# A change to a kernel

A Trainium2 kernel in Tile. Each change is traced through the code before it is run; then its result is given, and at the end why.

## The inputs

From the reference program:

~~~python
D_MODEL = 2048
BATCH = 1
SEQ = 512
DEPTH = 1
GDN_HEADS = 8
GDN_HEAD_DIM = 128
GDN_CONV = 4
GDN_CHUNK = 64
GDN_QK = GDN_HEADS * GDN_HEAD_DIM
GDN_V = GDN_HEADS * GDN_HEAD_DIM
GDN_CONV_CH = 2 * GDN_QK + GDN_V
MLA_HEADS = 8
QK_NOPE = 128
QK_ROPE = 64
V_HEAD = 128
Q_LORA = 512
KV_LORA = 512
ROPE_THETA = 10000.0
Q_BLOCK = 128
MAX_POS_OFFSET = 1024
MIX_WIDTH = GDN_V + MLA_HEADS * V_HEAD
D_FF = ((8 * D_MODEL + 3 * 256 - 1) // (3 * 256)) * 256
EPS = 1e-6
IN_WIDTH = GDN_CONV_CH + GDN_V + 2 * GDN_HEADS + Q_LORA + KV_LORA + QK_ROPE
IN_SPLITS = (
    GDN_CONV_CH,
    GDN_CONV_CH + GDN_V,
    GDN_CONV_CH + GDN_V + GDN_HEADS,
    GDN_CONV_CH + GDN_V + 2 * GDN_HEADS,
    GDN_CONV_CH + GDN_V + 2 * GDN_HEADS + Q_LORA,
    GDN_CONV_CH + GDN_V + 2 * GDN_HEADS + Q_LORA + KV_LORA,
)
kernel_name = "hymba_gdn_mla_swiglu_layer"
_drawn_inputs = setup_inputs
def setup_inputs(seed: int = 0) -> dict:
    key = jax.random.key(seed)
    ks = jax.random.split(key, 20)
    L = DEPTH
    f32 = jnp.float32
    def nrm(k, shape, fan_in):
        return jax.random.normal(k, shape, f32) * fan_in ** -0.5
    def gain(k, shape):
        return 1.0 + 0.02 * jax.random.normal(k, shape, f32)
    x = jax.random.normal(ks[0], (BATCH, SEQ, D_MODEL), f32)
    offsets = jax.random.randint(ks[1], (BATCH, 1), 0, MAX_POS_OFFSET, dtype=jnp.int32)
    positions = offsets + jnp.arange(SEQ, dtype=jnp.int32)[None, :]
    attn_norm_w = gain(ks[2], (L, D_MODEL))
    w_in = nrm(ks[3], (L, D_MODEL, IN_WIDTH), D_MODEL)
    conv_w = nrm(ks[4], (L, GDN_CONV, GDN_CONV_CH), GDN_CONV)
    a_log = jnp.log(jax.random.uniform(ks[5], (L, GDN_HEADS), f32, 1.0, 16.0))
    dt = jnp.exp(jax.random.uniform(ks[6], (L, GDN_HEADS), f32, math.log(1e-3), math.log(1e-1)))
    dt_bias = dt + jnp.log(-jnp.expm1(-dt))
    gdn_norm_w = gain(ks[7], (L, GDN_HEAD_DIM))
    q_norm_w = gain(ks[8], (L, Q_LORA))
    w_uq = nrm(ks[9], (L, Q_LORA, MLA_HEADS * (QK_NOPE + QK_ROPE)), Q_LORA)
    kv_norm_w = gain(ks[10], (L, KV_LORA))
    w_ukv = nrm(ks[11], (L, KV_LORA, MLA_HEADS * (QK_NOPE + V_HEAD)), KV_LORA)
    mla_out_norm_w = gain(ks[12], (L, V_HEAD))
    w_out = nrm(ks[13], (L, MIX_WIDTH, D_MODEL), MIX_WIDTH)
    ffn_norm_w = gain(ks[14], (L, D_MODEL))
    w_gate = nrm(ks[15], (L, D_MODEL, D_FF), D_MODEL)
    w_up = nrm(ks[16], (L, D_MODEL, D_FF), D_MODEL)
    w_down = nrm(ks[17], (L, D_FF, D_MODEL), D_FF)
    final_norm_w = gain(ks[18], (D_MODEL,))
    return {"x": x, "positions": positions, "attn_norm_w": attn_norm_w, "w_in": w_in,
            "conv_w": conv_w, "a_log": a_log, "dt_bias": dt_bias, "gdn_norm_w": gdn_norm_w,
            "q_norm_w": q_norm_w, "w_uq": w_uq, "kv_norm_w": kv_norm_w, "w_ukv": w_ukv,
            "mla_out_norm_w": mla_out_norm_w, "w_out": w_out, "ffn_norm_w": ffn_norm_w,
            "w_gate": w_gate, "w_up": w_up, "w_down": w_down, "final_norm_w": final_norm_w}
def setup_inputs(seed=0):
    import zlib
    import numpy as np
    out = dict(_drawn_inputs(seed))
    spreads = {}
    factors = {'gdn_norm_w': 7.977,
     'q_norm_w': 5.173,
     'kv_norm_w': 3.342,
     'mla_out_norm_w': 5.109,
     'ffn_norm_w': 4.606,
     'final_norm_w': 2.835}
    for name, (base, spread) in spreads.items():
        noise = np.random.default_rng([zlib.crc32(name.encode()), seed]).standard_normal(out[name].shape)
        drawn = base * np.exp(spread * noise) if base else spread * noise
        out[name] = __import__('jax').numpy.asarray(drawn.astype(out[name].dtype))
    for name, factor in factors.items():
        out[name] = (out[name] * factor).astype(out[name].dtype)
    return out
~~~

## The kernel

This version passes the check below.

~~~python
import math
from contextlib import ExitStack
import numpy as np
import concourse.bass as bass
import concourse.tile as tile
from concourse import mybir
from concourse._compat import with_exitstack
F32 = mybir.dt.float32
F32R = mybir.dt.float32r
I32 = mybir.dt.int32
AF = mybir.ActivationFunctionType
ALU = mybir.AluOpType
AX = mybir.AxisListType
PSUM = bass.MemoryType.PSUM
P = 128
S = 512
D = 2048
NT = S // P
KD = D // P
NH = 8
DFF = 5632
NFF = DFF // P
EPS = 1e-6
ROPE_THETA = 10000.0
IN_W = 5200
BA0 = 4096
CQ0 = 4112
CKV0 = 4624
KR0 = 5136
SCALE = 192.0 ** -0.5
ORDER = "0p01p01p1p"
BASE = 16
NB = P // BASE
LEVELS = (16, 32, 64)
NEG = -1.0e30
C_UP, C_ONE, C_CAUS = (i * P for i in range(3))
C_LV = 3 * P
C_FREQ = C_LV + len(LEVELS) * P
C_SGN = C_FREQ + 1
C_BLK = C_SGN + 1
C_ROW = C_BLK + NB
C_N = C_ROW + BASE
TWO_PI = 2.0 * math.pi
def _pieces():
    out, rest = [], TWO_PI
    for k in range(3):
        e = math.floor(math.log2(rest))
        q = 2.0 ** (e - 8)
        c = math.floor(rest / q) * q
        out.append(c)
        rest -= c
    out.append(float(np.float32(rest)))
    return out
PI_PARTS = _pieces()
def _constants():
    c = np.zeros((P, C_N), np.float32)
    r = np.arange(P)
    c[:, C_UP:C_UP + P] = r[:, None] <= r[None, :]
    c[:, C_ONE:C_ONE + P] = 1.0
    c[:, C_CAUS:C_CAUS + P] = np.where(r[None, :] <= r[:, None], 0.0, NEG)
    c[:, C_BLK:C_BLK + NB] = r[:, None] // BASE == np.arange(NB)[None, :]
    c[:, C_ROW:C_ROW + BASE] = r[:, None] % BASE == np.arange(BASE)[None, :]
    for i, b in enumerate(LEVELS):
        blk = r // b
        m = (blk[:, None] % 2 == 0) & (blk[None, :] == blk[:, None] + 1)
        c[:, C_LV + i * P:C_LV + (i + 1) * P] = m
    half = 32
    inv = np.float32(ROPE_THETA) ** (-np.arange(half, dtype=np.float32) / np.float32(half))
    c[:, C_FREQ] = inv.astype(np.float32)[r % half]
    c[:, C_SGN] = np.where(r % 64 < 32, 1.0, -1.0)
    return c
@with_exitstack
def layer_kernel(ctx: ExitStack, tc: tile.TileContext, x, positions, w_in, a_log, dt_bias, w_uq, w_ukv,
                 w_out, w_gate, w_up, w_down, final_norm_w, first, consts, out):
    nc = tc.nc
    const = ctx.enter_context(tc.tile_pool(name="const", bufs=1))
    wp = ctx.enter_context(tc.tile_pool(name="wp", bufs=3))
    ps = {}
    ps_stack = ctx.enter_context(ExitStack())
    def banks(**tags):
        ps_stack.close()
        ps.clear()
        for tag, n in tags.items():
            ps[tag] = ps_stack.enter_context(tc.tile_pool(name="ps_" + tag, bufs=n, space=PSUM, reuse_waits="tile"))
    def pbank(tag):
        return ps[tag].tile([P, S], F32, name=tag, tag=tag)
    def acc():
        return pbank("acc")
    def bank():
        return pbank("bank")
    banks(acc=4, bank=4)
    def load_w(src, k, n, dst=None):
        raw = wp.tile([P, 1024], F32, name="raw", tag="raw", bufs=2)
        if dst is None:
            hi = wp.tile([P, 1024], F32R, name="whi", tag="whi")
            lo = wp.tile([P, 1024], F32R, name="wlo", tag="wlo")
        else:
            hi, lo = dst
        v = raw[:, :k * n].rearrange("p (k n) -> p k n", k=k)
        off = 0
        for part in (src if isinstance(src, list) else [src]):
            if len(part.shape) == 4:
                w = part.shape[2] * part.shape[3]
                v4 = v[:, :, off:off + w].rearrange("p k (a n) -> p k a n", a=part.shape[2])
                for j in range(k):
                    nc.sync.dma_start(v4[:, j], part[:, j])
            else:
                w = part.shape[2]
                nc.sync.dma_start(v[:, :, off:off + w], part)
            off += w
        nc.scalar.copy(hi[:, :k * n], raw[:, :k * n])
        nc.vector.tensor_tensor(out=lo[:, :k * n], in0=raw[:, :k * n],
                                in1=hi[:, :k * n].bitcast(F32), op=ALU.subtract)
        return (hi[:, :k * n].rearrange("p (k n) -> p k n", k=k),
                lo[:, :k * n].rearrange("p (k n) -> p k n", k=k))
    def mm3(ps, lh, ll, rh, rl, start, stop):
        nc.tensor.matmul(ps, lhsT=lh, rhs=rh, start=start, stop=False)
        nc.tensor.matmul(ps, lhsT=lh, rhs=rl, start=False, stop=False)
        nc.tensor.matmul(ps, lhsT=ll, rhs=rh, start=False, stop=stop)
    def mm(ps, l, r, start=True, stop=True):
        nc.tensor.matmul(ps, lhsT=l, rhs=r, start=start, stop=stop)
    cst = const.tile([P, C_N], F32, name="cst")
    fst = const.tile([P, 3, P], F32, name="fst")
    hn = const.tile([P, 4, NH], F32, name="hn")
    vec = const.tile([P, 2, P], F32, name="vec")
    rbc = const.tile([P, S], F32, name="rbc")
    nhalf = const.tile([P, 8], F32, name="nhalf")
    ident = fst[:, 0, :]
    upper = cst[:, C_UP:C_UP + P]
    ones = cst[:, C_ONE:C_ONE + P]
    causal = cst[:, C_CAUS:C_CAUS + P]
    def over_tiles(ap):
        return ap.rearrange("p (o c) -> p o c", o=1).broadcast_to([P, NT, P])
    def rsq(out_ap, in_ap):
        nc.gpsimd.tensor_tensor(out=out_ap, in0=in_ap, in1=nhalf[:, :in_ap.shape[1]], op=ALU.pow)
    w_in_v = w_in.rearrange("(k p) n -> p k n", p=P)
    w_uq_v = w_uq.rearrange("(k p) (h c) -> p k h c", p=P, c=192)
    w_ukv_v = w_ukv.rearrange("(k p) (h c) -> p k h c", p=P, c=256)
    w_out_v = w_out.rearrange("(k p) n -> p k n", p=P)
    wg_v = w_gate.rearrange("(k p) n -> p k n", p=P)
    wu_v = w_up.rearrange("(k p) n -> p k n", p=P)
    wd_v = w_down.rearrange("(k p) n -> p k n", p=P)
    left = ExitStack()
    ctx.enter_context(left)
    right = ExitStack()
    ctx.enter_context(right)
    def pool(stack, name, bufs=1, side=None):
        return stack.enter_context(tc.tile_pool(name=name, bufs=bufs, side=side, reuse_waits="tile"))
    hT_stack = right.enter_context(ExitStack())
    hpool = pool(hT_stack, "hT", side="right")
    hh = hpool.tile([P, KD, S], F32R, name="hh")
    hl = hpool.tile([P, KD, S], F32R, name="hl")
    xv = x.rearrange("(t p) d -> p t d", p=P)
    ssx = const.tile([P, NT, 4], F32, name="ssx")
    st4 = const.tile([P, 8], F32, name="st4")
    rstd = const.tile([P, NT], F32, name="rstd")
    pre = []
    xin = left.enter_context(ExitStack())
    xp = pool(xin, "xin", bufs=4)
    nc.sync.dma_start(fst, first)
    nc.scalar.dma_start(hn[:, 0, :], a_log.rearrange("(o h) -> o h", o=1).broadcast_to([P, NH]))
    nc.scalar.dma_start(hn[:, 1, :], dt_bias.rearrange("(o h) -> o h", o=1).broadcast_to([P, NH]))
    nc.vector.memset(nhalf, -0.5)
    xc = [xp.tile([P, NT, S], F32, name="xc", tag="xc") for _ in range(4)]
    for c in range(4):
        for o, n in ((0, 256), (256, 256)) if c == 0 else ((0, S),):
            nc.sync.dma_start(xc[c][:, :, o:o + n], xv[:, :, c * S + o:c * S + o + n])
        if c < 3:
            pre.append(load_w(w_in_v[:, 4 * c:4 * c + 4, 0:256], 4, 256))
    nc.sync.dma_start(cst, consts)
    vp = bank()
    nc.tensor.transpose(vp[:, P:P + 42], fst[0:42, 2, :], ident[0:42, 0:42])
    nc.vector.tensor_copy(vec[:, 1, 0:42], vp[:, P:P + 42])
    for k in range(KD):
        c, dk = divmod(k, 4)
        tp = bank()
        for t4 in range(NT):
            nc.tensor.transpose(tp[:, t4 * P:(t4 + 1) * P], xc[c][:, t4, dk * P:(dk + 1) * P], ident)
        wk = vec[:, 1, k:k + 1]
        nc.scalar.mul(hh[:, k, :], tp, wk)
        nc.vector.scalar_tensor_tensor(out=hl[:, k, :], in0=tp, scalar=wk,
                                       in1=hh[:, k, :].bitcast(F32), op0=ALU.mult, op1=ALU.subtract)
    vp = bank()
    nc.tensor.transpose(vp[:, 0:96], fst[0:96, 1, :], ident[0:96, 0:96])
    nc.vector.tensor_copy(vec[:, 0, 0:96], vp[:, 0:96])
    for c in range(4):
        for t4 in range(NT):
            jx = xp.tile([P, S], F32, name="jx", tag="jx", bufs=1)
            nc.scalar.activation(jx, xc[c][:, t4, :], AF.Square, accum_out=ssx[:, t4, c:c + 1])
    nc.vector.tensor_reduce(out=st4[:, 0:4], in_=ssx, op=ALU.add, axis=AX.X)
    nc.vector.tensor_scalar(out=st4[:, 0:4], in0=st4[:, 0:4], scalar1=1.0 / D, scalar2=EPS,
                            op0=ALU.mult, op1=ALU.add)
    rsq(rstd, st4[:, 0:4])
    def rows_of(pl_, col, dst, tag, bufs=1):
        dg = pl_.tile([P, NT, P], F32, name="dg", tag=tag, bufs=bufs)
        rp = bank()
        for t4 in range(NT):
            nc.vector.tensor_scalar(out=dg[:, t4, :], in0=ident, scalar1=col[:, t4:t4 + 1], scalar2=None,
                                    op0=ALU.mult)
            mm(rp[:, t4 * P:(t4 + 1) * P], ones, dg[:, t4, :])
        if dst is not None:
            nc.vector.tensor_copy(dst, rp)
        return rp
    rows_of(xp, rstd, rbc, "dg")
    rstd2 = const.tile([P, NT], F32, name="rstd2")
    nc.vector.tensor_tensor(out=rstd2, in0=rstd, in1=rstd, op=ALU.mult)
    xin.close()
    aw = vec[:, 1, 0:16]
    fw = vec[:, 1, 16:32]
    qw = vec[:, 1, 32:36]
    kvw = vec[:, 1, 36:40]
    gw = vec[:, 1, 40:41]
    mw = vec[:, 1, 41:42]
    mix_stack = left.enter_context(ExitStack())
    mixg = pool(mix_stack, "mixg").tile([P, NH, S], F32, name="mixg")
    mla_left = left.enter_context(ExitStack())
    cp = pool(mla_left, "cp")
    cqh = cp.tile([P, NT, S], F32R, name="cqh")
    cql = cp.tile([P, NT, S], F32R, name="cql")
    cosT = cp.tile([P, S], F32, name="cosT")
    sinT = cp.tile([P, S], F32, name="sinT")
    krh = cp.tile([P, S], F32R, name="krh")
    krl = cp.tile([P, S], F32R, name="krl")
    gd_stack = left.enter_context(ExitStack())
    gd = pool(gd_stack, "gd", bufs=2)
    dram = gd_stack.enter_context(tc.tile_pool(name="dram", bufs=2, space=bass.MemoryType.DRAM))
    def t4view(ap):
        return ap.rearrange("p (t c) -> p t c", t=NT)
    def split(dst_h, dst_l, src, w=None):
        if w is None:
            nc.scalar.copy(dst_h, src)
            nc.vector.tensor_tensor(out=dst_l, in0=src, in1=dst_h.bitcast(F32), op=ALU.subtract)
        else:
            nc.scalar.mul(dst_h, src, w)
            nc.vector.scalar_tensor_tensor(out=dst_l, in0=src, scalar=w, in1=dst_h.bitcast(F32),
                                           op0=ALU.mult, op1=ALU.subtract)
    def rotate(src, dst_h, dst_l, t1, t2):
        nc.vector.tensor_tensor(out=t1, in0=src, in1=cosT, op=ALU.mult)
        for b in range(4):
            o, i = slice(b * 32, b * 32 + 32), slice((b ^ 1) * 32, (b ^ 1) * 32 + 32)
            nc.vector.tensor_tensor(out=t2[o], in0=src[i], in1=sinT[i], op=ALU.mult)
        nc.gpsimd.tensor_tensor(out=t1, in0=t1, in1=t2, op=ALU.add)
        split(dst_h, dst_l, t1)
    def row(name, bufs=2):
        return gd.tile([P, S], F32, name="s_" + name, tag=name, bufs=bufs)
    ba = const.tile([P, NT, 16], F32, name="ba")
    def narrow():
        a = acc()
        for kk in range(2):
            ks = slice(8 * kk, 8 * kk + 8)
            wh, wl = load_w([w_in_v[:, ks, KR0:KR0 + 64], w_in_v[:, ks, BA0:BA0 + 16]], 8, 80)
            for j in range(8):
                k = 8 * kk + j
                mm3(a[0:80, :], wh[:, j, :], wl[:, j, :], hh[:, k, :], hl[:, k, :], k == 0, k == KD - 1)
        n80 = row("es")
        nc.vector.tensor_tensor(out=n80[0:80], in0=a[0:80, :], in1=rbc[0:80], op=ALU.mult)
        tp = bank()
        for t4 in range(NT):
            nc.tensor.transpose(tp[:, t4 * P:t4 * P + 80], n80[0:80, t4 * P:(t4 + 1) * P], ident[0:80, 0:80])
        nc.vector.tensor_copy(ba, t4view(tp)[:, :, 64:80])
        krd = row("R")
        nc.scalar.copy(krd[0:64], n80[0:64])
        nc.scalar.copy(krd[64:128], n80[0:64])
        return krd
    sc = const.tile([P, 10, NT, NH], F32, name="sc")
    ea, tt_, ab, e_, z_, pl, beta, g_, gc, dec = (sc[:, i] for i in range(10))
    egc = const.tile([P, NT, NH], F32, name="egc")
    egl = const.tile([P, NT, NH], F32, name="egl")
    def perhead(row):
        return hn[:, row:row + 1, :].broadcast_to([P, NT, NH])
    gT = gd.tile([40, S], F32R, name="gT", tag="gT", bufs=1)
    sel = const.tile([40, NH], F32R, name="sel")
    def gates():
        bb = ba[:, :, 0:NH]
        aa = ba[:, :, NH:2 * NH]
        nc.scalar.activation(hn[:, 2, :], hn[:, 0, :], AF.Exp)
        nc.scalar.activation(e_, bb, AF.Exp, scale=-1.0)
        nc.vector.tensor_scalar(out=e_, in0=e_, scalar1=1.0, scalar2=None, op0=ALU.add)
        nc.vector.reciprocal(beta, e_)
        nc.vector.tensor_tensor(out=tt_, in0=aa, in1=perhead(1), op=ALU.add)
        nc.scalar.activation(ab, tt_, AF.Abs)
        nc.scalar.activation(ea, ab, AF.Exp, scale=-1.0)
        nc.vector.tensor_scalar(out=z_, in0=ea, scalar1=2.0, scalar2=None, op0=ALU.add)
        nc.vector.reciprocal(pl, z_)
        nc.vector.tensor_tensor(out=ea, in0=ea, in1=pl, op=ALU.mult)
        nc.vector.tensor_tensor(out=z_, in0=ea, in1=ea, op=ALU.mult)
        nc.vector.tensor_scalar(out=pl, in0=z_, scalar1=1.0 / 15.0, scalar2=None, op0=ALU.mult)
        for d in (13.0, 11.0, 9.0, 7.0, 5.0, 3.0):
            nc.vector.scalar_tensor_tensor(out=pl, in0=pl, scalar=1.0 / d, in1=z_, op0=ALU.add, op1=ALU.mult)
        nc.vector.scalar_tensor_tensor(out=pl, in0=pl, scalar=1.0, in1=ea, op0=ALU.add, op1=ALU.mult)
        nc.vector.tensor_scalar(out=tt_, in0=tt_, scalar1=0.0, scalar2=None, op0=ALU.max)
        nc.vector.scalar_tensor_tensor(out=pl, in0=pl, scalar=2.0, in1=tt_, op0=ALU.mult, op1=ALU.add)
        nc.vector.scalar_tensor_tensor(out=g_, in0=pl, scalar=-1.0, in1=perhead(2), op0=ALU.mult, op1=ALU.mult)
        gp = bank()
        gf = g_.rearrange("p t h -> p (t h)")
        n32 = NT * NH
        mm(gp[:, 0:n32], upper, gf)
        mm(gp[:, n32:2 * n32], ones, gf)
        gps = gp[:, 0:n32].rearrange("p (t h) -> p t h", t=NT)
        glp = gp[:, n32:2 * n32].rearrange("p (t h) -> p t h", t=NT)
        nc.vector.tensor_copy(gc, gps)
        nc.scalar.activation(egc, gc, AF.Exp)
        nc.scalar.activation(egl, glp, AF.Exp)
        nc.vector.tensor_tensor(out=dec, in0=glp, in1=gc, op=ALU.subtract)
        nc.scalar.activation(dec, dec, AF.Exp)
        tg = bank()
        for t4 in range(NT):
            nc.tensor.transpose(tg[0:8, t4 * P:(t4 + 1) * P], gc[:, t4, :], ident)
        nc.vector.memset(gT.bitcast(I32), 0)
        nc.scalar.copy(gT[0:8], tg[0:8, :])
        nc.vector.tensor_tensor(out=gT[32:40], in0=tg[0:8, :], in1=gT[0:8].bitcast(F32), op=ALU.subtract)
        nc.vector.tensor_copy(sel, ident[0:40, 0:8])
        nc.vector.tensor_copy(sel[32:40], ident[32:40, 32:40])
    def rotary_tables():
        pos = gd.tile([P, S], I32, name="pos", tag="kbe", bufs=1)
        nc.scalar.dma_start(pos, positions.broadcast_to([P, S]))
        ang = row("kdec", 1)
        nq = row("vb", 1)
        nq_h = row("qe", 1)
        nc.vector.tensor_copy(ang, pos)
        nc.vector.tensor_scalar(out=ang, in0=ang, scalar1=cst[:, C_FREQ:C_FREQ + 1], scalar2=None, op0=ALU.mult)
        m1 = 1.5 * 2.0 ** 23
        m2 = 1.5 * 2.0 ** 34
        nc.vector.tensor_scalar(out=nq, in0=ang, scalar1=1.0 / TWO_PI, scalar2=m1, op0=ALU.mult, op1=ALU.add)
        nc.vector.tensor_scalar(out=nq, in0=nq, scalar1=m1, scalar2=None, op0=ALU.subtract)
        nc.vector.tensor_scalar(out=nq_h, in0=nq, scalar1=m2, scalar2=None, op0=ALU.add)
        nc.vector.tensor_scalar(out=nq_h, in0=nq_h, scalar1=m2, scalar2=None, op0=ALU.subtract)
        nc.vector.tensor_tensor(out=nq, in0=nq, in1=nq_h, op=ALU.subtract)
        for cpart in PI_PARTS:
            for part in (nq_h, nq):
                nc.vector.scalar_tensor_tensor(out=ang, in0=part, scalar=-cpart, in1=ang, op0=ALU.mult, op1=ALU.add)
        nc.vector.tensor_scalar(out=ang, in0=ang, scalar1=3.1415925, scalar2=-3.1415925, op0=ALU.min, op1=ALU.max)
        nc.scalar.activation(cosT, ang, AF.Sin, scale=0.5)
        nc.scalar.activation(sinT, ang, AF.Sin)
        nc.vector.tensor_tensor(out=cosT, in0=cosT, in1=cosT, op=ALU.mult)
        nc.vector.tensor_scalar(out=cosT, in0=cosT, scalar1=-2.0, scalar2=1.0, op0=ALU.mult, op1=ALU.add)
        nc.vector.tensor_scalar(out=sinT, in0=sinT, scalar1=cst[:, C_SGN:C_SGN + 1], scalar2=None, op0=ALU.mult)
    heads = {}
    def project(hp, pre=()):
        heads[hp] = [{"kq": gd.tile([P, 2, S], F32, name="kq", tag="kq")} for _ in range(2)]
        for part in range(4):
            accs = [acc() for _ in range(2)]
            c0 = part * 1024 + hp * 256
            for kk in range(4):
                if part == 0 and kk < len(pre):
                    wh, wl = pre[kk]
                else:
                    wh, wl = load_w(w_in_v[:, 4 * kk:4 * kk + 4, c0:c0 + 256], 4, 256)
                for f in range(2):
                    for j in range(4):
                        k = 4 * kk + j
                        fs = slice(f * P, (f + 1) * P)
                        mm3(accs[f], wh[:, j, fs], wl[:, j, fs], hh[:, k, :], hl[:, k, :], k == 0, k == KD - 1)
            for f in range(2):
                hd = heads[hp][f]
                if part == 3:
                    zt = gd.tile([P, S], F32, name="zt", tag="zt")
                    nc.vector.tensor_tensor(out=zt, in0=accs[f], in1=rbc, op=ALU.mult)
                    nc.scalar.activation(zt, zt, AF.Silu)
                    hd["z"] = zt
                    continue
                ct = part * NH + hp * 2 + f
                u = gd.tile([P, S + 4], F32, name="u", tag="u", bufs=1)
                y = gd.tile([P, S], F32, name="y", tag="y", bufs=1)
                nc.gpsimd.memset(u[:, 0:3], 0.0)
                nc.vector.tensor_tensor(out=u[:, 3:3 + S], in0=accs[f], in1=rbc, op=ALU.mult)
                nc.vector.tensor_scalar(out=y, in0=u[:, 3:3 + S], scalar1=vec[:, 0, 72 + ct:73 + ct],
                                        scalar2=None, op0=ALU.mult)
                for j in (2, 1, 0):
                    nc.vector.scalar_tensor_tensor(out=y, in0=u[:, j:j + S],
                                                   scalar=vec[:, 0, j * 24 + ct:j * 24 + ct + 1], in1=y,
                                                   op0=ALU.mult, op1=ALU.add)
                if part == 2:
                    vt = gd.tile([P, S], F32, name="vt", tag="vt", bufs=3)
                    nc.scalar.activation(vt, y, AF.Silu)
                    hd["v"] = vt
                else:
                    nc.scalar.activation(hd["kq"][:, 1 - part, :], y, AF.Silu)
            yield
    def delta(h):
        hd = heads[h // 2][h % 2]
        kT, qT, vT = hd["kq"][:, 0, :], hd["kq"][:, 1, :], hd["v"]
        def sq(name, bufs=2):
            return gd.tile([P, NT, P], F32, name=name, tag=name, bufs=bufs)
        def small(name, n=NT):
            return gd.tile([P, n], F32, name=name, tag=name)
        junk = gd.tile([P, P], F32, name="junk", tag="junk", bufs=1)
        def transposed(src):
            tp = bank()
            for t4 in range(NT):
                nc.tensor.transpose(tp[:, t4 * P:(t4 + 1) * P], src[:, t4 * P:(t4 + 1) * P], ident)
            return t4view(tp)
        ssk, rk, rk2, s1, s2, s3, ssq = (small(n) for n in ("ssk", "rk", "rk2", "s1", "s2", "s3", "ssq"))
        ktm = transposed(kT)
        for t4 in range(NT):
            nc.scalar.activation(junk, ktm[:, t4, :], AF.Square, accum_out=ssk[:, t4:t4 + 1])
        nc.vector.tensor_scalar(out=ssk, in0=ssk, scalar1=EPS, scalar2=None, op0=ALU.add)
        nc.vector.reciprocal(rk2, ssk)
        nc.vector.tensor_tensor(out=s1, in0=beta[:, :, h], in1=rk2, op=ALU.mult)
        gr = bank()
        mm(gr, sel[:, h:h + 1].broadcast_to([40, P]), gT)
        es, bm = sq("es"), sq("bm", 1)
        nc.vector.tensor_tensor(out=es, in0=t4view(gr), in1=gc[:, :, h:h + 1].broadcast_to([P, NT, P]),
                                op=ALU.subtract)
        nc.scalar.activation(es, es, AF.Abs)
        nc.scalar.activation(es, es, AF.Exp, scale=-1.0)
        qe = gd.tile([P, S], F32, name="qe", tag="qe", bufs=1)
        nc.scalar.activation(qe, gr, AF.Exp)
        for tp in range(2):
            kk = bank()
            kv = kk.rearrange("p (t a c) -> p t a c", t=2, a=2)
            for j in range(2):
                sl = slice((2 * tp + j) * P, (2 * tp + j + 1) * P)
                mm(kv[:, j], kT[:, sl], hd["kq"][:, :, sl])
            for j in range(2):
                t4 = 2 * tp + j
                nc.vector.scalar_tensor_tensor(out=bm[:, t4, :], in0=kv[:, j, 0, :], scalar=s1[:, t4:t4 + 1],
                                               in1=es[:, t4, :], op0=ALU.mult, op1=ALU.mult)
            nc.vector.tensor_tensor(out=es[:, 2 * tp:2 * tp + 2, :], in0=kv[:, :, 1, :],
                                    in1=es[:, 2 * tp:2 * tp + 2, :], op=ALU.mult)
        T, R, Y = sq("T", 1), sq("R"), sq("Y", 1)
        blk = cst[:, C_BLK:C_BLK + NB].rearrange("p (o n q) -> p o n q", o=1, q=1)
        dd = gd.tile([P, NT, BASE], F32, name="dd", tag="dd", bufs=1)
        dr = dram.tile([P, NT * BASE], F32, name="dr", tag="dr")
        rep_ = gd.tile([P, BASE, NT, BASE], F32, name="rep", tag="rep", bufs=1)
        xs = gd.tile([P, BASE, NT], F32, name="xs", tag="xs", bufs=1)
        xt = gd.tile([P, BASE, NT], F32, name="xt", tag="xt", bufs=1)
        nc.vector.tensor_tensor(out=Y.rearrange("p t (n c) -> p t n c", c=BASE),
                                in0=bm.rearrange("p t (n c) -> p t n c", c=BASE),
                                in1=blk.broadcast_to([P, NT, NB, BASE]), op=ALU.mult)
        nc.vector.tensor_reduce(out=dd, in_=Y.rearrange("p t (n c) -> p t c n", c=BASE), op=ALU.add, axis=AX.X)
        nc.scalar.dma_start(dr, dd.rearrange("p t c -> p (t c)"))
        nc.scalar.dma_start(rep_.rearrange("p r t c -> p (r t c)"),
                            dr.rearrange("(n o r) q -> n o (r q)", n=NB, o=1).broadcast_to([NB, BASE, BASE * NT * BASE]))
        nc.gpsimd.tensor_copy(xs, cst[:, C_ROW:C_ROW + BASE].rearrange("p (r o) -> p r o", o=1)
                              .broadcast_to([P, BASE, NT]))
        for c in range(BASE - 1):
            n = BASE - 1 - c
            nc.vector.tensor_tensor(out=xt[:, c + 1:], in0=rep_[:, c + 1:, :, c],
                                    in1=xs[:, c:c + 1, :].broadcast_to([P, n, NT]), op=ALU.mult)
            nc.vector.tensor_tensor(out=xs[:, c + 1:], in0=xs[:, c + 1:], in1=xt[:, c + 1:], op=ALU.subtract)
        nc.vector.tensor_tensor(out=R.rearrange("p t (n c) -> p t n c", c=BASE),
                                in0=xs.rearrange("p r (t o) -> p t o r", o=1).broadcast_to([P, NT, NB, BASE]),
                                in1=blk.broadcast_to([P, NT, NB, BASE]), op=ALU.mult)
        def flip(src, dst):
            fp = bank()
            for t4 in range(NT):
                nc.tensor.transpose(fp[:, t4 * P:(t4 + 1) * P], src[:, t4, :], ident)
            nc.scalar.copy(dst, t4view(fp))
        def cols(ap):
            return ap.rearrange("p (t o) -> p t o", o=1).broadcast_to([P, NT, P])
        rsq(rk, ssk)
        nc.vector.scalar_tensor_tensor(out=s3, in0=s1, scalar=-1.0, in1=egc[:, :, h], op0=ALU.mult, op1=ALU.mult)
        nc.vector.tensor_tensor(out=s2, in0=beta[:, :, h], in1=rk, op=ALU.mult)
        kbe, kdec, vb = sq("kbe", 1), sq("kdec", 1), sq("vb", 1)
        nc.vector.tensor_tensor(out=kbe, in0=ktm, in1=cols(s3), op=ALU.mult)
        for t4 in range(NT):
            nc.scalar.mul(kdec[:, t4, :], ktm[:, t4, :], dec[:, t4, h:h + 1])
        flip(R, T)
        vtm = transposed(vT)
        nc.vector.tensor_tensor(out=vb, in0=vtm, in1=cols(s2), op=ALU.mult)
        qtm = transposed(qT)
        for t4 in range(NT):
            nc.scalar.activation(junk, qtm[:, t4, :], AF.Square, accum_out=ssq[:, t4:t4 + 1])
        nc.gpsimd.tensor_tensor(out=qe, in0=qT, in1=qe, op=ALU.mult)
        nc.gpsimd.tensor_tensor(out=es, in0=es, in1=over_tiles(upper), op=ALU.mult)
        yield
        for i, b in enumerate(LEVELS):
            zp = bank()
            for t4 in range(NT):
                mm(zp[:, t4 * P:(t4 + 1) * P], bm[:, t4, :], R[:, t4, :])
            nc.vector.tensor_tensor(out=Y, in0=t4view(zp),
                                    in1=over_tiles(cst[:, C_LV + i * P:C_LV + (i + 1) * P]), op=ALU.mult)
            dp = bank()
            for t4 in range(NT):
                mm(dp[:, t4 * P:(t4 + 1) * P], T[:, t4, :], Y[:, t4, :])
            odd = R.rearrange("p t c -> p (t c)").rearrange("p (n w b) -> p n w b", w=2, b=b)[:, :, 1, :]
            dodd = dp.rearrange("p (n w b) -> p n w b", w=2, b=b)[:, :, 1, :]
            nc.vector.tensor_tensor(out=odd, in0=odd, in1=dodd, op=ALU.subtract)
            if b != LEVELS[-1]:
                flip(R, T)
        wT = gd.tile([P, S], F32, name="wT", tag="vt", bufs=3)
        w_ps = bank()
        for t4 in range(NT):
            mm(w_ps[:, t4 * P:(t4 + 1) * P], kbe[:, t4, :], R[:, t4, :])
        nc.scalar.copy(wT, w_ps)
        op = bank()
        st = None
        for t4 in range(NT):
            sl = slice(t4 * P, (t4 + 1) * P)
            sp = bank()
            mm(sp[:, 0:P], R[:, t4, :], vb[:, t4, :], True, st is None)
            if st is not None:
                mm(sp[:, 0:P], wT[:, sl], st, False, True)
            vn = gd.tile([P, P], F32, name="vn", tag="vn")
            nc.vector.tensor_copy(vn, sp[:, 0:P])
            if st is not None:
                mm(op[:, sl], qe[:, sl], st, True, False)
            mm(op[:, sl], es[:, t4, :], vn, st is None, True)
            if t4 < NT - 1:
                mm(sp[:, P:2 * P], kdec[:, t4, :], vn)
                s_new = gd.tile([P, P], F32, name="st", tag="st")
                if st is None:
                    nc.vector.tensor_copy(s_new, sp[:, P:2 * P])
                else:
                    nc.vector.scalar_tensor_tensor(out=s_new, in0=st, scalar=egl[:, t4, h:h + 1],
                                                   in1=sp[:, P:2 * P], op0=ALU.mult, op1=ALU.add)
                st = s_new
        sso, f = small("sso"), small("f")
        for t4 in range(NT):
            nc.scalar.activation(junk, op[:, t4 * P:(t4 + 1) * P], AF.Square, accum_out=sso[:, t4:t4 + 1])
        nc.vector.tensor_scalar(out=ssq, in0=ssq, scalar1=EPS, scalar2=EPS * P, op0=ALU.add, op1=ALU.mult)
        nc.vector.scalar_tensor_tensor(out=sso, in0=sso, scalar=1.0 / P, in1=ssq, op0=ALU.mult, op1=ALU.add)
        rsq(f, sso)
        on = sq("kbe", 1)
        for t4 in range(NT):
            nc.vector.tensor_scalar(out=on[:, t4, :], in0=op[:, t4 * P:(t4 + 1) * P], scalar1=f[:, t4:t4 + 1],
                                    scalar2=None, op0=ALU.mult)
        yield
        mp = bank()
        for t4 in range(NT):
            nc.tensor.transpose(mp[:, t4 * P:(t4 + 1) * P], on[:, t4, :], ident)
        nc.vector.scalar_tensor_tensor(out=mixg[:, h, :], in0=mp, scalar=gw, in1=hd["z"], op0=ALU.mult, op1=ALU.mult)
        yield
    def latent(c0, accs):
        for pr in range(2):
            a2 = [acc() for _ in range(2)]
            for kk in range(4):
                cs = c0 + pr * 256
                wh, wl = load_w(w_in_v[:, 4 * kk:4 * kk + 4, cs:cs + 256], 4, 256)
                for f in range(2):
                    for j in range(4):
                        k = 4 * kk + j
                        fs = slice(f * P, (f + 1) * P)
                        mm3(a2[f], wh[:, j, fs], wl[:, j, fs], hh[:, k, :], hl[:, k, :], k == 0, k == KD - 1)
            accs += a2
            yield
    def normed(accs, w4, h_, l_, direct):
        lf = gd.tile([P, NT, S], F32, name="lat", tag="lat", bufs=1)
        ss = gd.tile([P, S], F32, name="ssl", tag="y", bufs=1)
        for f in range(NT):
            src = accs[f]
            if not direct:
                src = lf[:, f, :]
                nc.vector.tensor_copy(src, accs[f])
            if f == 0:
                nc.scalar.activation(ss, src, AF.Square)
            else:
                s2 = gd.tile([P, S + 4], F32, name="s2l", tag="u", bufs=1)
                nc.scalar.activation(s2[:, :S], src, AF.Square)
                nc.vector.tensor_tensor(out=ss, in0=ss, in1=s2[:, :S], op=ALU.add)
        sp = bank()
        for t4 in range(NT):
            mm(sp[:, t4 * P:(t4 + 1) * P], ss[:, t4 * P:(t4 + 1) * P], ones)
        col = gd.tile([P, 8], F32, name="col", tag="col")
        nc.vector.tensor_tensor(out=col[:, 4:8], in0=t4view(sp)[:, :, 0], in1=rstd2, op=ALU.mult)
        nc.vector.tensor_scalar(out=col[:, 4:8], in0=col[:, 4:8], scalar1=1.0 / S, scalar2=EPS,
                                op0=ALU.mult, op1=ALU.add)
        rsq(col[:, 0:4], col[:, 4:8])
        nc.vector.tensor_tensor(out=col[:, 0:4], in0=col[:, 0:4], in1=rstd, op=ALU.mult)
        rows_of(gd, col, ss, "Y")
        for f in range(NT):
            src = accs[f] if direct else lf[:, f, :]
            nc.vector.scalar_tensor_tensor(out=lf[:, f, :], in0=src, scalar=w4[:, f:f + 1], in1=ss,
                                           op0=ALU.mult, op1=ALU.mult)
            split(h_[:, f, :], l_[:, f, :], lf[:, f, :])
    for _ in project(0, pre):
        pass
    krd = narrow()
    gates()
    rotary_tables()
    rotate(krd, krh, krl, row("es"), row("R"))
    cq_ps, ckv_ps = [], []
    def latents():
        yield from latent(CQ0, cq_ps)
        normed(cq_ps, qw, cqh, cql, False)
        yield from latent(CKV0, ckv_ps)
    for hp in range(NH // 2):
        fill = project(hp + 1) if hp < NH // 2 - 1 else latents()
        d0, d1 = delta(2 * hp), delta(2 * hp + 1)
        for g in (ORDER):
            next({"0": d0, "1": d1, "p": fill}[g], None)
    hT_stack.close()
    banks(op=2, score=2, acc=2, bank=2)
    x2 = pool(right, "x2", side="right").tile([P, NT, D], F32, name="x2")
    mla_right = right.enter_context(ExitStack())
    ckp = pool(mla_right, "ckv", side="right")
    ckh = ckp.tile([P, NT, S], F32R, name="ckh")
    ckl = ckp.tile([P, NT, S], F32R, name="ckl")
    mgp = {"b": pool(mla_right, "mgb", side="right")}
    for c in range(4):
        nc.scalar.dma_start(x2[:, :, c * S:(c + 1) * S], xv[:, :, c * S:(c + 1) * S])
    def mix_group(slot):
        return tuple(mgp[slot].tile([P, 4, S], F32R, name=f"mg{n}", tag=f"mg{n}") for n in "hl")
    def gdn_group(g):
        mh, ml = mix_group("b")
        for h in range(4):
            split(mh[:, h, :], ml[:, h, :], mixg[:, 4 * g + h, :])
        return mh, ml
    def out_part(k0, mg, c, last=False):
        cs = slice(c * S, (c + 1) * S)
        ws = [load_w(w_out_v[:, k0 + 2 * kk:k0 + 2 * kk + 2, cs], 2, S) for kk in range(2)]
        for t4 in range(NT):
            sl = slice(t4 * P, (t4 + 1) * P)
            a = acc()
            for k in range(4):
                wh, wl = ws[k // 2]
                mm3(a, mg[0][:, k, sl], mg[1][:, k, sl], wh[:, k % 2, :], wl[:, k % 2, :], k == 0, k == 3)
            nc.vector.tensor_tensor(out=x2[:, t4, cs], in0=a, in1=x2[:, t4, cs], op=ALU.add)
            if last:
                jo = mp_.tile([P, S], F32, name="jo", tag="on", bufs=1)
                nc.scalar.activation(jo, x2[:, t4, cs], AF.Square, accum_out=ssx[:, t4, c:c + 1])
    mg_g = gdn_group(0)
    normed(ckv_ps, kvw, ckh, ckl, True)
    gd_stack.close()
    mgp["a"] = pool(mla_right, "mga", side="right")
    mp_ = pool(mla_left, "mla", bufs=2)
    out_part(0, mg_g, 0)
    def proj_lat(src, part, n_out):
        wh, wl = load_w(src, NT, 128 * n_out)
        res = []
        for f in range(n_out):
            a = acc()
            fs = slice(f * P, (f + 1) * P)
            for k in range(NT):
                mm3(a, wh[:, k, fs], wl[:, k, fs], part[0][:, k, :], part[1][:, k, :], k == 0, k == NT - 1)
            res.append(a)
        return res
    def q_pair(hp):
        hs = slice(2 * hp, 2 * hp + 2)
        qn = []
        for a in proj_lat(w_uq_v[:, :, hs, 0:128], (cqh, cql), 2):
            th = mp_.tile([P, S], F32R, name="qnh", tag="qnh")
            tl = mp_.tile([P, S], F32R, name="qnl", tag="qnl")
            split(th, tl, a)
            qn.append((th, tl))
        (a,) = proj_lat(w_uq_v[:, :, hs, 128:192], (cqh, cql), 1)
        qrh = mp_.tile([P, S], F32R, name="qrh", tag="qrh", bufs=1)
        qrl = mp_.tile([P, S], F32R, name="qrl", tag="qrl", bufs=1)
        rotate(a, qrh, qrl, mp_.tile([P, S], F32, name="t1", tag="t1", bufs=1),
               mp_.tile([P, S], F32, name="t2", tag="t2", bufs=1))
        return qn, (qrh, qrl)
    def k_pair(hp):
        kn = []
        for a in proj_lat(w_ukv_v[:, :, 2 * hp:2 * hp + 2, 0:128], (ckh, ckl), 2):
            th = mp_.tile([P, S], F32R, name="knh", tag="knh")
            tl = mp_.tile([P, S], F32R, name="knl", tag="knl")
            split(th, tl, a)
            kn.append((th, tl))
        return kn
    def v_pair(hp):
        wh, wl = load_w(w_ukv_v[:, :, 2 * hp:2 * hp + 2, 128:256], NT, 256)
        v = mp_.tile([P, NT, 256], F32, name="v", tag="v")
        for tp in range(2):
            a = acc()
            for j in range(2):
                t4 = 2 * tp + j
                sl = slice(t4 * P, (t4 + 1) * P)
                for k in range(NT):
                    mm3(a[:, j * 256:(j + 1) * 256], ckh[:, k, sl], ckl[:, k, sl], wh[:, k, :], wl[:, k, :],
                        k == 0, k == NT - 1)
            nc.scalar.copy(v[:, 2 * tp:2 * tp + 2, :].rearrange("p t c -> p (t c)"), a)
        return v
    def attend(h, qn, qr, kn, v, mg):
        rows = slice(64 * (h % 2), 64 * (h % 2) + 64)
        nm, ssum, sso, f = (mp_.tile([P, NT], F32, name=n, tag=n) for n in ("nmx", "ssum", "sso", "fo"))
        op = pbank("op")
        for i in range(NT):
            n = max((i + 1) * P, 256)
            qs = slice(i * P, (i + 1) * P)
            sp = pbank("score")
            seq = [(qn[0][:, qs], kn[0][:, :n]), (qn[0][:, qs], kn[1][:, :n]), (qn[1][:, qs], kn[0][:, :n]),
                   (qr[0][rows, qs], krh[rows, :n]), (qr[0][rows, qs], krl[rows, :n]),
                   (qr[1][rows, qs], krh[rows, :n])]
            for j, (l, r) in enumerate(seq):
                mm(sp[:, :n], l, r, j == 0, j == len(seq) - 1)
            n = (i + 1) * P
            nc.vector.tensor_tensor(out=sp[:, qs], in0=sp[:, qs], in1=causal, op=ALU.add)
            nc.vector.tensor_reduce(out=nm[:, i:i + 1], in_=sp[:, :n], op=ALU.max, axis=AX.X)
            nc.vector.tensor_scalar(out=nm[:, i:i + 1], in0=nm[:, i:i + 1], scalar1=-SCALE, scalar2=None, op0=ALU.mult)
            pr = mp_.tile([P, S], F32, name="pr", tag="pr")
            nc.scalar.activation(pr[:, :n], sp[:, :n], AF.Exp, bias=nm[:, i:i + 1], scale=SCALE,
                                 accum_out=ssum[:, i:i + 1])
            pp = bank()
            for j in range(i + 1):
                nc.tensor.transpose(pp[:, j * P:(j + 1) * P], pr[:, j * P:(j + 1) * P], ident)
            pt = mp_.tile([P, S], F32, name="pt", tag="pt")
            nc.vector.tensor_copy(pt[:, :n], pp[:, :n])
            for j in range(i + 1):
                mm(op[:, qs], pt[:, j * P:(j + 1) * P], v[:, j, (h % 2) * P:(h % 2 + 1) * P], j == 0, j == i)
        junk = mp_.tile([P, P], F32, name="junk2", tag="junk2", bufs=1)
        for t4 in range(NT):
            nc.scalar.activation(junk, op[:, t4 * P:(t4 + 1) * P], AF.Square, accum_out=sso[:, t4:t4 + 1])
        nc.vector.tensor_tensor(out=ssum, in0=ssum, in1=ssum, op=ALU.mult)
        nc.vector.tensor_scalar(out=ssum, in0=ssum, scalar1=EPS, scalar2=None, op0=ALU.mult)
        nc.vector.scalar_tensor_tensor(out=sso, in0=sso, scalar=1.0 / P, in1=ssum, op0=ALU.mult, op1=ALU.add)
        rsq(f, sso)
        on = mp_.tile([P, NT, P], F32, name="on", tag="on", bufs=1)
        for t4 in range(NT):
            nc.vector.tensor_scalar(out=on[:, t4, :], in0=op[:, t4 * P:(t4 + 1) * P], scalar1=f[:, t4:t4 + 1],
                                    scalar2=None, op0=ALU.mult)
        tp = bank()
        for t4 in range(NT):
            nc.tensor.transpose(tp[:, t4 * P:(t4 + 1) * P], on[:, t4, :], ident)
        split(mg[0][:, h % 4, :], mg[1][:, h % 4, :], tp, mw)
    mg_a = mix_group("a")
    for hp in range(NH // 2):
        qp, kn, v = q_pair(hp), k_pair(hp), v_pair(hp)
        if hp == 2:
            mg_b = mix_group("b")
        for f in range(2):
            attend(2 * hp + f, qp[0][f], qp[1], kn[f], v, mg_a if hp < 2 else mg_b)
        if hp < 2:
            if hp:
                mg_g = gdn_group(hp)
            for c in range(hp == 0, 4):
                out_part(4 * hp, mg_g, c)
        else:
            for c in range(2 * hp - 4, 2 * hp - 2):
                out_part(8, mg_a, c)
    for c in range(4):
        out_part(12, mg_b, c, True)
    banks(acc=4, bank=4)
    mla_left.close()
    mix_stack.close()
    mla_right.close()
    ap_ = pool(left, "act", bufs=2)
    f_stack = left.enter_context(ExitStack())
    fpool = pool(f_stack, "ffn")
    fh = fpool.tile([P, KD, S], F32R, name="fh")
    fl = fpool.tile([P, KD, S], F32R, name="fl")
    fin = ap_.tile([P, D], F32, name="fin", bufs=1)
    nc.scalar.dma_start(fin, final_norm_w.rearrange("(o d) -> o d", o=1).broadcast_to([P, D]))
    for k in range(KD):
        tp = bank()
        for t4 in range(NT):
            nc.tensor.transpose(tp[:, t4 * P:(t4 + 1) * P], x2[:, t4, k * P:(k + 1) * P], ident)
        split(fh[:, k, :], fl[:, k, :], tp, fw[:, k:k + 1])
    nc.vector.tensor_reduce(out=st4[:, 0:4], in_=ssx, op=ALU.add, axis=AX.X)
    nc.vector.tensor_scalar(out=st4[:, 0:4], in0=st4[:, 0:4], scalar1=1.0 / D, scalar2=EPS,
                            op0=ALU.mult, op1=ALU.add)
    rsq(rstd, st4[:, 0:4])
    rows_of(ap_, rstd, rbc, "dg")
    NG = NFF // 4
    def gate_up(g):
        ah = ap_.tile([P, 4, S], F32R, name="ah", tag="ah")
        al = ap_.tile([P, 4, S], F32R, name="al", tag="al")
        for pr in range(2):
            c0 = g * S + pr * 256
            gs = []
            for w_v in (wg_v, wu_v):
                a2 = [acc() for _ in range(2)]
                for kk in range(4):
                    wh, wl = load_w(w_v[:, 4 * kk:4 * kk + 4, c0:c0 + 256], 4, 256)
                    for f in range(2):
                        fs = slice(f * P, (f + 1) * P)
                        for j in range(4):
                            k = 4 * kk + j
                            mm3(a2[f], wh[:, j, fs], wl[:, j, fs], fh[:, k, :], fl[:, k, :], k == 0, k == KD - 1)
                for f in range(2):
                    if w_v is wg_v:
                        s = ap_.tile([P, S], F32, name="sg", tag="sg", bufs=4)
                        nc.vector.tensor_tensor(out=s, in0=a2[f], in1=rbc, op=ALU.mult)
                        nc.scalar.activation(s, s, AF.Silu)
                        gs.append(s)
                    else:
                        s = gs[f]
                        nc.vector.tensor_tensor(out=s, in0=a2[f], in1=s, op=ALU.mult)
                        split(ah[:, 2 * pr + f, :], al[:, 2 * pr + f, :], s)
        return ah, al
    def down(g, ah, al):
        for c in range(4):
            cs = slice(c * S, (c + 1) * S)
            ws = [load_w(wd_v[:, 4 * g + 2 * kk:4 * g + 2 * kk + 2, cs], 2, S) for kk in range(2)]
            for t4 in range(NT):
                sl = slice(t4 * P, (t4 + 1) * P)
                a = bank()
                for k in range(4):
                    wh, wl = ws[k // 2]
                    mm3(a, ah[:, k, sl], al[:, k, sl], wh[:, k % 2, :], wl[:, k % 2, :], k == 0, k == 3)
                nc.vector.scalar_tensor_tensor(out=x2[:, t4, cs], in0=a, scalar=rstd[:, t4:t4 + 1],
                                               in1=x2[:, t4, cs], op0=ALU.mult, op1=ALU.add)
    prev = None
    for g in range(NG):
        cur = gate_up(g)
        if prev is not None:
            down(g - 1, *prev)
        prev = cur
    f_stack.close()
    lp = pool(left, "last", bufs=2)
    out_v = out.rearrange("(t p) d -> p t d", p=P)
    ws = []
    for c in range(4):
        for kk in range(2):
            dst = tuple(lp.tile([P, 1024], F32R, name=f"l{n}{c}{kk}", bufs=1) for n in "hl")
            ws.append(load_w(wd_v[:, 4 * NG - 4 + 2 * kk:4 * NG - 2 + 2 * kk, c * S:(c + 1) * S], 2, S, dst))
    ah, al = prev
    for t4 in range(NT):
        sl = slice(t4 * P, (t4 + 1) * P)
        s1 = lp.tile([P, 2], F32, name="s1f", tag="s1f")
        ys = []
        for c in range(4):
            cs = slice(c * S, (c + 1) * S)
            a = bank()
            for k in range(4):
                wh, wl = ws[2 * c + k // 2]
                mm3(a, ah[:, k, sl], al[:, k, sl], wh[:, k % 2, :], wl[:, k % 2, :], k == 0, k == 3)
            nc.vector.scalar_tensor_tensor(out=x2[:, t4, cs], in0=a, scalar=rstd[:, t4:t4 + 1],
                                           in1=x2[:, t4, cs], op0=ALU.mult, op1=ALU.add)
            jf = lp.tile([P, S], F32, name="jf", tag="jf")
            nc.scalar.activation(jf, x2[:, t4, cs], AF.Square, accum_out=ssx[:, t4, c:c + 1])
            y = lp.tile([P, S], F32, name="yf", tag="yf", bufs=6)
            nc.vector.tensor_tensor(out=y, in0=x2[:, t4, cs], in1=fin[:, cs], op=ALU.mult)
            ys.append(y)
        nc.vector.tensor_reduce(out=s1[:, 0:1], in_=ssx[:, t4, :], op=ALU.add, axis=AX.X)
        nc.vector.tensor_scalar(out=s1[:, 0:1], in0=s1[:, 0:1], scalar1=1.0 / D, scalar2=EPS,
                                op0=ALU.mult, op1=ALU.add)
        rsq(s1[:, 1:2], s1[:, 0:1])
        for c in range(4):
            if c % 2:
                nc.scalar.mul(ys[c], ys[c], s1[:, 1:2])
            else:
                nc.vector.tensor_scalar(out=ys[c], in0=ys[c], scalar1=s1[:, 1:2], scalar2=None, op0=ALU.mult)
            nc.sync.dma_start(out_v[:, t4, c * S:(c + 1) * S], ys[c])
_INS = ["x", "positions", "w_in", "a_log", "dt_bias", "w_uq", "w_ukv", "w_out", "w_gate", "w_up", "w_down"]
_NORMS = ["attn_norm_w", "ffn_norm_w", "q_norm_w", "kv_norm_w", "gdn_norm_w", "mla_out_norm_w"]
def _first(inputs):
    f = np.zeros((P, 3, P), np.float32)
    f[:, 0, :] = np.eye(P)
    f[0:96, 1, :] = np.asarray(inputs["conv_w"])[0].reshape(96, P)
    f[0:42, 2, :] = np.concatenate([np.asarray(inputs[n])[0].reshape(-1, P) for n in _NORMS])
    return f
def kernel(**inputs):
    import concourse.bacc as bacc
    from concourse.bass_utils import run_bass_kernel_spmd
    nc = bacc.Bacc("TRN2", target_bir_lowering=False, num_devices=1)
    arrays = {f"in_{n}": np.ascontiguousarray(inputs[n])[0] for n in _INS}
    arrays["in_positions"] = arrays["in_positions"][None]
    arrays["in_final_norm_w"] = np.ascontiguousarray(inputs["final_norm_w"])
    arrays["in_first"] = _first(inputs)
    arrays["in_consts"] = _constants()
    args = [nc.dram_tensor(n, a.shape, mybir.dt.from_np(a.dtype), kind="ExternalInput").ap()
            for n, a in arrays.items()]
    args.append(nc.dram_tensor("out_0", (S, D), F32, kind="ExternalOutput").ap())
    with tile.TileContext(nc) as tc:
        layer_kernel(tc, *args)
    r = run_bass_kernel_spmd(nc, [arrays], core_ids=[0])
    return r.results[0]["out_0"].reshape(1, S, D)
~~~

## The check

Each version is built for the chip and then run in the instruction-level simulator with its race detector on. The run must end, and the outputs must be finite and agree with the reference within bounds. A version can fail by a data race, a semaphore race, a deadlock, NaN or inf, wrong values, a read of memory that it has not written, or a refusal by the build. The simulator fills memory that was never written with NaN and refuses most reads of bytes that still belong to an earlier tile. Tile gives a tile its slot at its first write; tiles of one tag take their slots in the order in which the code first writes them, while other ready work may be reordered; a deadlock over slots is found when the kernel is built. The race detector takes semaphore waits and drains, with what follows from them, as order. Queue order serves between TensorE's matmuls and transposes, except in the row-tile case below; on another engine it does not order a compute instruction's write after an earlier compute instruction's read, whatever the distance. It also counts as data races, when nothing orders them, two engines on one PSUM bank and 32-partition quadrant, reads included; two matmuls from different row tiles of one tiling mode into one bank and quadrant; and two Pool instructions in which different Q7 cores both read or both write the same 16 partitions, the cores being counted from each operand's start partition. A wait on an engine's compute instruction covers its earlier compute instructions. Most reads of SBUF or PSUM bytes last written under another tensor's name are refused, padding included.

## Change 1, to the kernel above

~~~diff
--- before.py
+++ after.py
@@ -28,7 +28,7 @@
 CKV0 = 4624
 KR0 = 5136
 SCALE = 192.0 ** -0.5
-ORDER = "0p01p01p1p"
+ORDER = "00p01p1p1p"
 BASE = 16
 NB = P // BASE
 LEVELS = (16, 32, 64)
~~~

### Trace

1. The diff has one hunk: `ORDER` goes from `"0p01p01p1p"` to `"00p01p1p1p"`. It alters the order in which `for g in (ORDER)` advances `d0`, `d1` and `fill` in each of four trips. No shape, pool size or index changes. Tags that could be affected include `kq`, `vt`, `es`, `R`, `Y`, `kbe`, `u`, `y`, `zt`, and the PSUM tags `acc` and `bank`.

2. Are the generators still run to their ends? The old string has three `0`, three `1`, four `p`; the new one also has 0,0,0 / 1,1,1 / p,p,p,p. `delta` yields three times, the last after the `mixg[:, h, :]` write, so all its work runs. `project` yields once per part, four parts. `latents` runs two CQ yields, then at the third `p` `normed(cq_ps, ...)` plus the first CKV pair, then the second pair. All four `ckv_ps` banks are issued. Counts agree.

3. The sequences, with segments s1, s2, s3:
old: d0s1, p0, d0s2, d1s1, p1, d0s3, d1s2, p2, d1s3, p3.
new: d0s1, d0s2, p0, d0s3, d1s1, p1, d1s2, p2, d1s3, p3.
What moves is d0s2 ahead of p0, and d0s3 ahead of d1s1 and p1. The tail p2, d1s3, p3 is unchanged.

4. `kq` has two slots. Trip hp=0: heads 0 and 1 hold both. p0 (`part` 0) first writes head 2's `hd["kq"][:, 1 - part, :]`, needing head 0's slot, last read in d0s1 (`qe` product, `mm(kv[:, j], ...)`, `transposed(qT)`). That is earlier in the code. Head 3's write needs head 1's slot, whose readers sit in d1s1, later in the code. Is this a cycle? d1s1 needs head 1's `kq`, `vt`, `bank`, `es`, `bm`, `kbe` and others, none produced by p0's blocked write. The blocked write holds `y`, which only `project` and `normed` use. Other ready work may be reordered past it, so d1s1 runs and frees the slot. Trips hp=1 and 2 repeat this; at hp=3 `latents` allocates no `kq`.

5. `kbe` has one slot. Code order is: d0 `kbe` (s1), d0 `on` (end of s2), d1 `kbe` (s1), d1 `on`. The order is the same in both strings. `on` is freed by `nc.tensor.transpose(mp[...], on[:, t4, :], ident)` in d0s3. That now precedes d1s1 in code, so d1's `kbe` waits only on earlier work.

6. `vt` has three slots. hp=0: v0, v1, then w0 in d0s2 takes the third. w1 in d1s2 takes the slot of v0, read in d0s1. p2 writes v2 and v3, which need v1 (read in d1s1) and w0 (last read in d0s2). The order v0, v1, w0, w1, v2, v3 stands and every releaser is earlier. In the middle trips v2 and v3 play v0 and v1. hp=3 adds only two `wT` tiles.

7. `bank` has four slots and its order does change: `mp` of d0 now comes before d1s1's `ktm`, `gr`, `kk`. Could `mp` wait on something behind it? It needs `on`, from d0s2's `op` and `f`. The earlier tiles are `op` and four `sp`, freed by d0s2's own reads. Within d0s2, `op` is held while the `sp` tiles rotate through the other three slots; `st` chains forward only. `mp` then frees after `mixg` is written. d1s1 starts with `ktm` held up to `kbe` and `kdec`; `kbe` waits on `mp`'s transposes, already in a slot. No cycle.

8. `acc` is used by `project` and `latent` alone, in unchanged order. At hp=3 the third `p` runs `normed`, whose `rows_of(gd, col, ss, "Y")` takes the single `Y` slot after d1s2's last `Y` use in `LEVELS`; that relation is also kept. Its `sp` and `rp` banks follow d1s2's banks and precede d1s3's `mp`; `rp` is freed by the copy to `ss`.

9. Single-slot `bm`, `qe`, `T`, `junk`, `rep`, `xs`: d0's last use is in s2, ahead of d1s1, in both strings. `es` and `R` keep two. `zt`: p3 writes the next `z` tiles after d0s3 and d1s3 read theirs.

10. Data values: d0 writes `mixg[:, h, :]` and d1 the next head's plane, so they are disjoint. No arithmetic order inside a head changes. No new Pool instruction, partition start or PE tile appears. PSUM tiles keep separate banks, and semaphores are generated from the accesses.

11. Weighing: the riskiest access is head 3's `kq` write in p0 ahead of d1s1's reads; independence of d1s1 from `u`, `y` and `acc` closes it. d0s2 no longer has p0 ahead of it in the code, which can only shift time. The forecast is a pass, with a small remainder for a slot deadlock at build.

Verdict before the run: it passes the check (chance of passing: 94 in 100).

### Result

The version passed the check.

## Why change 1 passed

A near version deadlocked:

~~~text
DeadlockException: Deadlock detected!
Tile ssl_5066 (needed by I-5067, InstActivation from kernel.py::547) is waiting for a slot of tag 'y' of pool 'gd' (bufs=1); all of that tag's slots are held by ssl_4621.
Tile dg_4646 (needed by I-4648, InstTensorScalarPtr from kernel.py::198) is waiting for a slot of tag 'Y' of pool 'gd' (bufs=1); all of that tag's slots are held by Y_4544.
Tile s2l_5071 (needed by I-5072, InstActivation from kernel.py::550) is waiting for a slot of tag 'u' of pool 'gd' (bufs=1); all of that tag's slots are held by s2l_5068.
[cut]
~~~

From that version to this one:

~~~diff
--- before.py
+++ after.py
@@ -29,5 +29,5 @@
 KR0 = 5136
 SCALE = 192.0 ** -0.5
-ORDER = "0p0p01p1p1"
+ORDER = "00p01p1p1p"
 BASE = 16
 NB = P // BASE
~~~

The place most easily broken is the third `p` of the last trip, where `latents()` runs `normed(cq_ps, ...)`. There `rows_of(gd, col, ss, "Y")` puts `dg` into tag `Y`, which has one slot. In `"00p01p1p1p"` that `p` follows the second `1`, so head 7's `Y` has had its last use in the `LEVELS` loop before `dg` is written.

In `"0p0p01p1p1"` the third `p` stands between the first and second `1`. `Y` is already written by the first, and its last readers, `mm(dp[...], T[:, t4, :], Y[:, t4, :])`, come with the second. The message shows that hold: `dg_4646` waits for tag `Y`, held by `Y_4544`.

The cycle likely closes through PSUM, though the printed part names no bank. `rp = bank()` is first written from `dg`, and the later `zp` and `dp` share its tag. By the stated rule that tiles of one tag are first written in code order, they cannot pass `rp`, so `Y` is never freed. `ssl_5066`, behind `ssl_4621`, and `s2l_5071`, behind `s2l_5068`, are likely consequences: they belong to the later `normed(ckv_ps, ...)`. The kernel before the change has the same tail, `1p1p`, after its last `0`, so its third `p` also follows the second `1`.

On a chip. No chip run of this version is shown, and a pass in the simulator leaves that open.

The trace in hindsight. Step 8 decided it: `dg` takes `Y` "after d1s2's last `Y` use in `LEVELS`", with `sp` and `rp` following that segment's banks. The near run fails where that relation is reversed. Step 8 did not say that `rp` would block `zp`, and step 11 gave first rank to `kq` instead.

Two false statements, both harmless: step 8, "`acc` is used by `project` and `latent` alone". `narrow`, `out_part`, `proj_lat`, `v_pair` and `gate_up` call `acc()` too; inside the `ORDER` loop only the two do. Step 9 puts the last use of `rep` and `xs` in s2; both are last read in s1, before the first `yield`, so they are still free ahead of d1s1. The three, three and four advances, the segment sequences and the `vt` order recount correctly.

The pass settles the build doubts over `kq`, `kbe` and `bank` for this order. No step rested on left-out lines.

To carry over. When a change reorders interleaved generators, check for each single-slot tag shared between them whether the holder's last use comes before the other's first write in code order. Where it does not, check whether the waiting tile feeds a PSUM tile that stands ahead, in its own tag, of the tiles the holder needs to finish.
